# A change to a kernel

A Trainium2 kernel in Tile. Each change is traced through the code before it is run; then its result is given, and at the end why.

## The inputs

From the reference program:

~~~python
D_MODEL = 1024
BATCH = 1
SEQ = 1024
DEPTH = 2
GRID_W = 64
NUM_MIXERS = 2
HEAD_DIM = 64
MIX_WIDTH = D_MODEL
A_HEADS = MIX_WIDTH // HEAD_DIM
A_WIN_ROWS = 8
A_WIN_COLS = 16
B_Q_HEADS = MIX_WIDTH // HEAD_DIM
B_KV_HEADS = 4
B_QBLK = 128
ROPE_THETA = 10000.0
ROPE_SECTION = HEAD_DIM // 2
PLE_DIM = 256
NORM_EPS = 1e-6
kernel_name = "hybrid_natten_gqa_axial_rope_encoder"
_drawn_inputs = setup_inputs
def setup_inputs(seed: int = 0) -> dict:
    key = jax.random.key(seed)
    ks = jax.random.split(key, 16)
    n_a = (DEPTH + NUM_MIXERS - 1) // NUM_MIXERS
    n_b = DEPTH // NUM_MIXERS
    kv_w = B_KV_HEADS * HEAD_DIM
    b_in_w = 2 * MIX_WIDTH + 2 * kv_w
    nrm = lambda k, shape, fan: jax.random.normal(k, shape, jnp.float32) * (fan ** -0.5)
    gain = lambda k, shape: 1.0 + 0.05 * jax.random.normal(k, shape, jnp.float32)
    return {
        "x": jax.random.normal(ks[0], (BATCH, SEQ, D_MODEL), jnp.float32),
        "p": jax.random.normal(ks[1], (DEPTH, BATCH, SEQ, PLE_DIM), jnp.float32),
        "norm_g": gain(ks[2], (DEPTH, D_MODEL)),
        "a_w_in": nrm(ks[3], (n_a, D_MODEL, 4 * MIX_WIDTH), D_MODEL),
        "a_rpb": 0.1 * jax.random.normal(ks[4], (n_a, A_HEADS, 2 * A_WIN_ROWS - 1, 2 * A_WIN_COLS - 1), jnp.float32),
        "a_w_out": nrm(ks[5], (n_a, MIX_WIDTH, D_MODEL), MIX_WIDTH),
        "b_w_in": nrm(ks[6], (n_b, D_MODEL, b_in_w), D_MODEL),
        "b_q_norm": gain(ks[7], (n_b, HEAD_DIM)),
        "b_k_norm": gain(ks[8], (n_b, HEAD_DIM)),
        "b_w_out": nrm(ks[9], (n_b, MIX_WIDTH, D_MODEL), MIX_WIDTH),
        "ple_norm_g": gain(ks[10], (DEPTH, D_MODEL)),
        "ple_w_gate": nrm(ks[11], (DEPTH, D_MODEL, D_MODEL), D_MODEL),
        "ple_w_proj": nrm(ks[12], (DEPTH, PLE_DIM, D_MODEL), PLE_DIM),
        "final_norm_g": gain(ks[13], (D_MODEL,)),
    }
def setup_inputs(seed=0):
    import zlib
    import numpy as np
    out = dict(_drawn_inputs(seed))
    spreads = {}
    factors = {'norm_g': 7.064, 'a_rpb': 8.0, 'b_q_norm': 8.0, 'b_k_norm': 8.0, 'ple_norm_g': 122.44}
    for name, (base, spread) in spreads.items():
        noise = np.random.default_rng([zlib.crc32(name.encode()), seed]).standard_normal(out[name].shape)
        drawn = base * np.exp(spread * noise) if base else spread * noise
        out[name] = __import__('jax').numpy.asarray(drawn.astype(out[name].dtype))
    for name, factor in factors.items():
        out[name] = (out[name] * factor).astype(out[name].dtype)
    return out
~~~

## The kernel

This version passes the check below. Parts that the changes do not touch are left out, as marked.

~~~python
import math
from contextlib import ExitStack
import numpy as np
import concourse.bass as bass
import concourse.tile as tile
from concourse import mybir
from concourse._compat import with_exitstack
from concourse.masks import make_identity
F32 = mybir.dt.float32
F32R = mybir.dt.float32r
BF16 = mybir.dt.bfloat16
I32 = mybir.dt.int32
AF = mybir.ActivationFunctionType
ALU = mybir.AluOpType
AX = mybir.AxisListType
PSUM = bass.MemoryType.PSUM
DRAM = bass.MemoryType.DRAM
NT = 8
KC = 8
D = 1024
HD = 64
NH = 16
EPS = 1e-6
BIG = 1e30
POOL1 = 4
POOL2 = 4
# ... lines 27 to 32 stand in the diff
        names += [("av", q, u) for u in range(2)]
    names += [("aqk", h) for h in range(16)]
    names += [("ag", p) for p in range(8)]
    for g in range(4):
        names += [("bq", g, u) for u in range(2)]
    for i in range(2):
        names += [("bkv", i, u) for u in range(2)]
    names += [("bg", p) for p in range(8)]
    for l in range(2):
        for hf in range(2):
# ... lines 43 to 52 left out
def lay_out(inp):
    g = {k: np.asarray(v) for k, v in inp.items()}
    W = np.empty((len(UNIT), 128, 1024), np.float32)
    def put(keys, cols, per):
        blk = cols.reshape(cols.shape[0] // 128, 128, -1).transpose(1, 0, 2)
        for u, key in enumerate(keys):
            W[UNIT[key]] = blk[:, u * per:(u + 1) * per].reshape(128, -1)
    aq, ak, av, ag = np.split(g["a_w_in"][0], 4, axis=1)
    for h in range(16):
        s = slice(h * HD, (h + 1) * HD)
        put([("aqk", h)], np.concatenate([aq[:, s], ak[:, s]], axis=1), 8)
# ... lines 64 to 66 left out
    bq, bk, bv, bg = bw[:, :1024], bw[:, 1024:1280], bw[:, 1280:1536], bw[:, 1536:]
    for p in range(8):
        s = slice(p * 128, (p + 1) * 128)
        put([("ag", p)], ag[:, s], 8)
        put([("bg", p)], bg[:, s], 8)
# ... lines 72 to 77 left out
        for hf in range(2):
# ... lines 79 to 90 left out
    rs = np.clip(r - 4, 0, 8)
# ... lines 92 to 112 left out
def trunk(ctx, tc, x, wts, rpb, gains, hgains, mask, rope, out):
# ... lines 114 to 116 left out
    wp1 = ctx.enter_context(tc.tile_pool(name="wp1", bufs=POOL1))
# ... lines 118 to 129 left out
    class Weights:
        def __init__(self):
            self.q = []
            self.staged = 0
            self.split = 0
            self.st = {}
            self.live = {0: 0, 1: 0, 2: 0, 3: 0}
            self.cap = {0: 99, 1: POOL1, 2: 0, 3: 0}
            self.alloc = {1: lambda: [wp1.tile([128, 1024], F32R, name=f"w{c}1") for c in "hl"]}
            self.clock = 0
            self.tiles = {}
            self.hold = None
            self.free_ht = False
            self.age = 3
            self.lag = 3
            self.last = -9
# ... lines 146 to 160 left out
        def pump(self, force=False):
            self.clock += 1
            self.stage(force)
            if self.split >= self.staged:
                return
            key, pid = self.q[self.split]
            if self.live[pid] >= self.cap[pid] or not (force or self.clock - self.st[key][1] >= self.age):
                return
            s, _ = self.st.pop(key)
            if key[0] == "y":
                t = key[2]
                s = s[:, :896].rearrange("p (k c) -> p k c", c=128)
                act.activation(HTh[:, t, 0:7], s, AF.Copy)
                dve.tensor_tensor(HTl[:, t, 0:7], s, HTh[:, t, 0:7], ALU.subtract)
                self.tiles[key] = (None, None, 0)
            else:
                hi, lo = self.alloc[pid]()
                act.activation(hi, s, AF.Copy)
                pool.tensor_tensor(lo, s, hi, ALU.subtract)
                self.tiles[key] = (hi, lo, pid)
                self.live[pid] += 1
            self.split += 1
            self.last = self.clock
        def get(self, key):
            while key not in self.tiles:
                n = self.split
                self.pump(True)
                assert self.split > n, ("no room for", key, self.q[self.split], self.live)
            return self.tiles[key][:2]
        def done(self, *keys):
            for key in keys:
                _, _, pid = self.tiles.pop(key)
                self.live[pid] -= 1
    WQ = Weights()
    WQ.hold = ("bg", 0)
    q = WQ.q
    q += [(("av", 0, 0), 1), (("av", 0, 1), 1), (("aqk", 0), 1)]
    for h in range(16):
        if h % 2 == 0:
            q.append((("ag", h // 2), 1))
        if h < 15:
            q.append((("aqk", h + 1), 1))
# ... lines 203 to 213 left out
    tail_units(0)
    q += [(("bkv", 0, 0), 1), (("bkv", 0, 1), 1), (("bq", 0, 0), 1), (("bq", 0, 1), 1), (("bg", 0), 1)]
    for gi in range(4):
        if gi > 0:
            q.append((("bg", 2 * gi), 1))
        if gi == 1:
            q += [(("bkv", 1, u), 1) for u in range(2)]
        if gi < 3:
# ... lines 222 to 249 stand in the diff
        spent = done = 0.0
# ... lines 251 to 257 stand in the diff
                d = dense.pop(0)
                d[0]()
                spent += d[1]
                if d[2]:
# ... lines 262 to 268 stand in the diff
        st = {}
        items = []
        for k0, k1 in chunks(KC, kstep):
            def f(k0=k0, k1=k1):
                if k0 == 0:
                    st["ps"] = alloc()
                wh, wl = WQ.get(key)
                rh = HTh[:, 4 * hf:4 * hf + 4]
                rl = HTl[:, 4 * hf:4 * hf + 4]
                for k in range(k0, k1):
                    c = slice(k * 128, (k + 1) * 128)
                    split3(st["ps"], wh[:, c], wl[:, c], rh[:, :, k, :], rl[:, :, k, :], k == 0, k == KC - 1)
                if k1 == KC:
                    if release:
                        WQ.done(*release)
                    evac(st["ps"])
            items.append((f, 650.0 * (k1 - k0), k1 == KC))
        return items
    def proj_N(keys, t, ncol, alloc, evac, release=(), kstep=4):
        st = {}
        items = []
        per = 1024 // ncol
        nk = per * len(keys)
        for k0, k1 in chunks(nk, kstep):
            def f(k0=k0, k1=k1):
                if k0 == 0:
                    st["ps"] = alloc()
                for k in range(k0, k1):
                    wh, wl = WQ.get(keys[k // per])
                    c = slice((k % per) * ncol, (k % per + 1) * ncol)
                    split3(st["ps"], HTh[:, t, k, :], HTl[:, t, k, :], wh[:, c], wl[:, c], k == 0, k == nk - 1)
                if k1 == nk:
                    if release:
                        WQ.done(*release)
                    evac(st["ps"])
            items.append((f, 3 * (ncol / 2.4 + 3) * (k1 - k0), k1 == nk))
        return items
# ... lines 306 to 311 left out
    def norms(sb, stat, n, xns, xts, gt, eng):
        wk = sb.tile([128, 8], F32, name="wkn", bufs=2)
        dve.tensor_scalar(stat[:, 2:2 + n], stat[:, 0:n], 1.0 / D, EPS, op0=ALU.mult, op1=ALU.add)
        rsqrt(stat[:, 4:4 + n], stat[:, 2:2 + n], wk)
        for i in range(n):
            r = stat[:, 4 + i:5 + i]
            if eng[i]:
                dve.scalar_tensor_tensor(xns[i], xts[i], r, gt, op0=ALU.mult, op1=ALU.mult)
            else:
                act.activation(xns[i], xts[i], AF.Copy, scale=r)
                pool.tensor_tensor(xns[i], xns[i], gt, ALU.mult)
    def to_ht(pt, t, xn, cs=(0, 1)):
        for c in cs:
# ... lines 325 to 327 left out
            act.activation(HTh[:, t, 4 * c:4 * c + 4], ps, AF.Copy)
            dve.tensor_tensor(HTl[:, t, 4 * c:4 * c + 4], ps, HTh[:, t, 4 * c:4 * c + 4], ALU.subtract)
    def head_end(sb, h, hf, rs, Ops, ylive, layer, gg):
        pair = h // 2
        b = (h % 2) * 64
        if h % 2 == 0:
            Y = sb.tile([128, 512], F32, name="Y", bufs=2)
            rb = sb.tile([128, 512], F32, name="rb", bufs=2)
            ylive[pair, hf] = (Y, rb)
        Y, rb = ylive[pair, hf]
        rinv = sb.tile([128, 4], F32, name="rinv", bufs=2)
        dve.reciprocal(rinv, rs)
# ... lines 340 to 348 stand in the diff
        del ylive[pair, hf]
        def fin_last():
            dve.tensor_tensor(Y, Y, G, ALU.mult)
            dve.tensor_tensor(Y, Y, rb, ALU.mult)
            y3 = Y.rearrange("p (t c) -> p t c", t=4)
            ts = slice(4 * hf, 4 * hf + 4)
            act.activation(HTh[:, ts, 7, :], y3, AF.Copy)
            dve.tensor_tensor(HTl[:, ts, 7, :], y3, HTh[:, ts, 7, :], ALU.subtract)
        def fin():
            pool.tensor_tensor(Y, Y, G, ALU.mult)
            pool.tensor_tensor(Y, Y, rb, ALU.mult)
            sync.dma_start(yD[layer][4 * hf:4 * hf + 4, :, pair, :].rearrange("t p c -> p t c"),
                           Y.rearrange("p (t c) -> p t c", t=4))
        return fin_last if pair == 7 else fin
    def gate_items(key, pair, hf, alloc, sb, gg):
        def evac(ps):
            th = sb.tile([128, 512], F32, name="th", bufs=2)
# ... lines 366 to 374 stand in the diff
        for hf in range(2):
            for t in range(NT):
                def f(hf=hf, t=t):
                    ps = alloc()
                    wh, wl = WQ.get(("pp", l, hf))
                    for u in range(2):
                        ph, pl = WQ.get(("pt", l, u))
                        c = slice(u * 512, (u + 1) * 512)
                        s = slice(t * 128, (t + 1) * 128)
                        split3(ps, ph[:, s], pl[:, s], wh[:, c], wl[:, c], u == 0, u == 1)
                    o = sb.tile([128, 512], F32, name="th", bufs=2)
                    act.activation(o, ps, AF.Copy)
                    act.dma_start(ppD[l][t, :, hf * 512:(hf + 1) * 512], o)
                    if t == NT - 1:
                        WQ.done(("pp", l, hf))
                        if hf == 1:
# ... lines 391 to 411 stand in the diff
            one = es.enter_context(tc.tile_pool(name="aone", bufs=1))
            pd = es.enter_context(tc.tile_pool(name="apd", bufs=2, space=PSUM))
            psS = es.enter_context(tc.tile_pool(name="aps", bufs=2, space=PSUM))
            psT = es.enter_context(tc.tile_pool(name="apt", bufs=2, space=PSUM))
            psO = es.enter_context(tc.tile_pool(name="apo", bufs=2, space=PSUM))
            V = one.tile([128, NT, 4, 128], F32R, name="V")
            PTh = one.tile([128, NT * 3, 128], F32R, name="PTh")
            PTl = one.tile([128, NT * 3, 128], F32R, name="PTl")
            MK = one.tile([128, 5, 128], F32, name="MK")
            def dalloc():
# ... lines 422 to 424 left out
            gg, ylive = {}, {}
            QS, KA, KB, TB, RS, SP, OP = {}, {}, {}, {}, {}, {}, {}
            later = Later()
            def v_items(qd, t):
                keys = [("av", qd, 0), ("av", qd, 1)]
                def evac(ps):
                    v = ps.rearrange("p (h d) -> p h d", h=4)
                    act.activation(V[:, t, :, 0:64], v, AF.Copy)
                    dve.tensor_tensor(V[:, t, :, 64:128], v, V[:, t, :, 0:64], ALU.subtract)
                return [d[0] for d in proj_N(keys, t, 256, valloc, evac, release=keys if t == NT - 1 else ())]
            def qk_evac(h, hf):
                def evac(ps):
# ... lines 437 to 441 left out
                    lo, hi = slice(0, 64), slice(64, 128)
                    act.activation(QS[h][lo, s], ps[lo], AF.Copy, scale=-0.125)
                    act.activation(KA[h][hi, s], ps[hi], AF.Copy)
                    act.activation(KA[h][lo, s], ps[hi], AF.Copy)
                    dve.scalar_tensor_tensor(QS[h][hi, s], ps[lo], -0.125, QS[h][lo, s], op0=ALU.mult, op1=ALU.subtract)
                    dve.tensor_tensor(KB[h][hi, s], ps[hi], KA[h][hi, s], ALU.subtract)
                    dve.tensor_copy(KB[h][lo, s], KB[h][hi, s])
                return evac
            def qk_items(h):
                it = []
                for hf in range(2):
                    it += proj_T(("aqk", h), hf, dalloc, qk_evac(h, hf), release=[("aqk", h)] if hf else ())
# ... lines 454 to 465 left out
            def f_S(h, j):
                k0, k1 = near(j)
                n = (k1 - k0 + 1) * 128
                ps = psS.tile([128, 512], F32, name="s")
                qt = QS[h][:, j * 128:(j + 1) * 128]
                ks = slice(k0 * 128, (k1 + 1) * 128)
                mm(ps[:, :n], qt, KA[h][:, ks], True, False)
                mm(ps[:, :n], qt, KB[h][:, ks], False, True)
                if j == 0:
                    RS[h] = sb.tile([128, 8], F32, name="rs", bufs=3)
                    tb = TB[h][:, 2:5:2]
                elif j == NT - 1:
                    tb = TB[h][:, 0:3:2]
                else:
                    tb = TB[h][:, 1:4]
                sp = sb.tile([128, 384], F32, name="sp", bufs=3)
                mn = sb.tile([128, 1], F32, name="mn", bufs=3)
                dve.tensor_tensor_reduce(out=sp[:, :n].rearrange("p (k c) -> p k c", c=128),
                                         in0=ps[:, :n].rearrange("p (k c) -> p k c", c=128), in1=tb,
                                         scale=1.0, scalar=1e38, op0=ALU.add, op1=ALU.min, accum_out=mn)
                SP[h, j] = (sp, mn)
            def f_E(h, j):
                k0, k1 = near(j)
                n = (k1 - k0 + 1) * 128
                sp, mn = SP[h, j]
                act.activation(sp[:, :n], sp[:, :n], AF.Exp, bias=mn, scale=-1.0, accum_out=RS[h][:, j:j + 1])
# ... lines 492 to 523 left out
            with ExitStack() as e2:
                ini = e2.enter_context(tc.tile_pool(name="ini", bufs=1))
                X, ss, wk = {}, {}, {}
# ... lines 527 to 530 left out
                wk = ini.tile([128, 24], F32, name="wki")
                def load(t):
                    X[t] = ini.tile([128, D], F32, name="X", bufs=7)
# ... lines 534 to 539 left out
                def scale(t):
# ... lines 541 to 566 left out
                vs = [v_items(0, t) for t in range(NT)]
# ... lines 568 to 593 left out
            sb = es.enter_context(tc.tile_pool(name="asb", bufs=2))
            WQ.alloc[3] = lambda: [qkp.tile([128, 1024], F32R, name=n) for n in ("KA", "KB")]
            def open3():
                WQ.cap[3] = 1
            table(0)
            f_S(0, 0)
            f_E(0, 0)
            f_S(0, 1)
            steps = [(h, j) for h in range(NH) for j in range(NT)]
            def av_and_v(h, kb):
                fs = [(lambda: f_AV(h, kb), CA[4])]
                if h % 4 == 3 and h < NH - 1:
                    fs += [(f, 0.0) for f in v_items(h // 4 + 1, kb)]
                return fs
            for h in range(NH):
                att = []
                for j in range(NT):
                    n = h * NT + j
                    def head(h=h, j=j):
                        later.tick()
                        if j == 1 and h + 1 < NH:
                            table(h + 1)
                    att.append((head, CA[0]))
                    att.append((lambda h=h, j=j: f_T(h, j), CA[1]))
                    if n + 1 < len(steps):
                        att.append((lambda n=n: f_E(*steps[n + 1]), CA[2]))
                    if n + 2 < len(steps):
                        att.append((lambda n=n: f_S(*steps[n + 2]), CA[3]))
                    if n >= 2:
                        att += av_and_v(*steps[n - 2])
                    if h == 14 and j == 7:
                        att.append((open3, 0.0))
                if h == NH - 1:
                    att += [(lambda: f_AV(NH - 1, NT - 2), CA[4]), (lambda: f_AV(NH - 1, NT - 1), CA[4])]
                dense = []
                if h < NH - 1:
                    dense += qk_items(h + 1)
                p = h // 2
                if h < 14:
                    dense += gate_items("ag", p, h % 2, dalloc, sb, gg)
                elif h == 14:
                    dense += gate_items("ag", 7, 0, dalloc, sb, gg) + gate_items("ag", 7, 1, dalloc, sb, gg)
                else:
# ... lines 637 to 647 stand in the diff
            sb = es.enter_context(tc.tile_pool(name="bsb", bufs=2))
            pd = es.enter_context(tc.tile_pool(name="bpd", bufs=1, space=PSUM))
            psS = es.enter_context(tc.tile_pool(name="bps", bufs=2, space=PSUM))
            psT = es.enter_context(tc.tile_pool(name="bpt", bufs=2, space=PSUM))
            psO = es.enter_context(tc.tile_pool(name="bpo", bufs=1, space=PSUM))
            PTh = one.tile([128, NT, 256], F32R, name="PTh")
            PTl = one.tile([128, NT, 256], F32R, name="PTl")
            def dalloc():
                return pd.tile([128, 512], F32, name="d")
            gg, ylive = {}, {}
            KA, KB, V, QT, QST, P, RS, OP = {}, {}, {}, {}, {}, {}, {}, {}
            later = Later()
            pro = [False, 0]
            def qalloc():
                pro[1] += 1
                if pro[0] and pro[1] % 2:
                    return psO.tile([128, 512], F32, name="o")[:, :256]
# ... lines 665 to 694 stand in the diff
                eng.tensor_tensor(r3, r3, rs[:, :, None].to_broadcast([128, nh, 64]), ALU.mult)
            def q_items(g, eng):
                keys = [("bq", g, 0), ("bq", g, 1)]
                items = []
                st = {}
                for t in range(NT):
# ... lines 701 to 717 stand in the diff
                for t in range(4):
# ... lines 719 to 731 stand in the diff
                st = {}
                for t in range(NT):
                    def evac(ps, t=t):
                        if t == 0:
                            st["raw"] = qtp.tile([128, NT, 128], F32, name="qt")
                            for j in range(2):
# ... lines 738 to 761 stand in the diff
            def q_stack(pair, hf):
                g = pair // 2
                ps = psT.tile([128, 4, 128], F32, name="t")
                c = slice((pair % 2) * 128, (pair % 2) * 128 + 128)
                for t in range(4):
                    pe.transpose(ps[:, t], QT[g, hf][:, t, c], ident)
                raw = sb.tile([128, 512], F32, name="th")
                act.activation(raw, ps.rearrange("p t c -> p (t c)"), AF.Copy)
                for j in range(2):
# ... lines 771 to 777 stand in the diff
            WQ.alloc[3] = lambda: [kp.tile([128, 1024], F32R, name=n) for n in ("KA", "KB")]
            steps = [(2 * p + j, hf, t) for p in range(8) for hf in range(2) for j in range(2) for t in range(4)]
            def f_S(h, hf, t):
                g = h // 4
                ps = psS.tile([128, 1024], F32, name="s")
                qt = QST[h, hf][:, t * 128:(t + 1) * 128]
                for kk, kt in enumerate((KA[g], KB[g])):
                    for c in range(2):
                        mm(ps[:, c * 512:(c + 1) * 512], qt, kt[:, c * 512:(c + 1) * 512], kk == 0, kk == 1)
                if t == 0:
                    RS[h, hf] = sb.tile([128, 4], F32, name="rs", bufs=3)
                mn = sb.tile([128, 1], F32, name="mn", bufs=3)
                dve.tensor_reduce(mn, ps, axis=AX.X, op=ALU.min)
                P[h, hf, t] = (ps, mn)
            def f_E(h, hf, t):
                ps, mn = P[h, hf, t]
                p = sb.tile([128, 1024], F32, name="P")
                act.activation(p, ps, AF.Exp, bias=mn, scale=-1.0, accum_out=RS[h, hf][:, t:t + 1])
                P[h, hf, t] = p
            def f_T(h, hf, t):
                p = P.pop((h, hf, t))
                c = slice((t % 2) * 128, (t % 2) * 128 + 128)
                for b in range(2):
# ... lines 801 to 805 left out
                    act.activation(PTh[:, ks, c], ps, AF.Copy)
                    dve.tensor_tensor(PTl[:, ks, c], ps, PTh[:, ks, c], ALU.subtract)
            def f_AV(h, hf, t):
# ... lines 809 to 811 left out
                for k in range(NT):
                    v = V[h // 4][:, k]
                    mm(o, v, PTh[:, k], t == 1 and k == 0, False)
                    mm(o, v, PTl[:, k], False, t == 3 and k == NT - 1)
                if t == 3:
                    fin = head_end(sb, h, hf, RS[h, hf], OP.pop((h, hf)), ylive, 1, gg)
                    if fin:
                        later.add(3, fin)
            pro[0] = True
            kv, qi = kv_items(0, dve), q_items(0, dve)
            glue = lambda f: (f, 0.0, False)
            pre = kv[:-2] + qi[:6] + kv[-2:-1] + qi[6:10] + kv[-1:] + qi[10:12]
            pre += [glue(lambda: q_stack(0, 0)), glue(lambda: f_S(*steps[0])), glue(lambda: f_E(*steps[0])),
                    glue(lambda: f_S(*steps[1]))]
            pre += qi[12:]
            for hf in range(2):
                pre += gate_items("bg", 0, hf, dalloc, sb, gg)
            for i, d in enumerate(pre):
                if i >= 2 and i % 2 == 0 and pend:
                    to_ht(psT, *pend.pop(0))
# ... lines 832 to 838 stand in the diff
                for n in range(32 * g, 32 * g + 32):
                    h, hf, t = steps[n]
                    att.append((later.tick, CB[0]))
                    if n >= 2 and n % 2 == 0:
                        att.append((lambda n=n: f_AV(*steps[n - 1]), CB[1]))
                    att.append((lambda n=n: f_T(*steps[n]), CB[2]))
                    if n + 1 < len(steps):
                        att.append((lambda n=n: f_E(*steps[n + 1]), CB[3]))
                    if n + 2 < len(steps):
                        att.append((lambda n=n: f_S(*steps[n + 2]), CB[4]))
                    if h % 2 == 1 and t == 0 and n + 4 < len(steps):
                        hn, fn, _ = steps[n + 4]
                        att.append((lambda hn=hn, fn=fn: q_stack(hn // 2, fn), 0.0))
                    if n == 116:
                        att.append((free_ht, 0.0))
                if g == 3:
                    att.append((lambda: f_AV(*steps[-1]), CB[1]))
                def gates(p):
                    return [i for hf in range(2) for i in gate_items("bg", p, hf, dalloc, sb, gg)]
                dense = []
                if g > 0:
                    dense += gates(2 * g)
                if g == 1:
                    dense += kv_items(1, pool)
                if g < 3:
                    qi = q_items(g + 1, pool)
                    dense += qi[:len(qi) // 2] + gates(2 * g + 1) + qi[len(qi) // 2:]
                else:
                    WQ.free_ht = False
# ... lines 868 to 873 stand in the diff
        with ExitStack() as es:
            one = es.enter_context(tc.tile_pool(name="done", bufs=1))
            sb = es.enter_context(tc.tile_pool(name="dsb", bufs=2))
            ps_d = es.enter_context(tc.tile_pool(name="dps", bufs=4, space=PSUM))
            ps_t = es.enter_context(tc.tile_pool(name="dpt", bufs=4, space=PSUM))
            wp2 = es.enter_context(tc.tile_pool(name=f"wp2{l}", bufs=POOL2))
            X = [one.tile([128, D], F32, name=f"X{t}") for t in range(NT)]
            WQ.alloc[2] = lambda: [wp2.tile([128, 1024], F32R, name=f"w{c}2") for c in "hl"]
            WQ.cap[2] = POOL2
            for t in range(NT):
                WQ.get(("y", l, t))
            for u in range(4):
                WQ.get(("out", l, 0, u))
            xs = x if l == 0 else xD
            for t in range(NT):
                sync.dma_start(X[t], xs[t])
# ... lines 890 to 892 left out
            def alloc():
                return ps_d.tile([128, 512], F32, name="d")
# ... lines 895 to 899 left out
            def pend_ht():
                clock[0] += 1
                if pend and pend[0][0] <= clock[0]:
                    to_ht(ps_t, *pend.pop(0)[1:])
            for kind in ("out", "ple"):
                for hf in range(2):
                    cs = slice(hf * 512, (hf + 1) * 512)
                    keys = [(kind, l, hf, u) for u in range(4)]
                    parts = []
                    for t in range(NT):
                        def evac(ps, t=t):
                            xt = X[t][:, cs]
                            if kind == "out":
                                dve.tensor_tensor(xt, ps, xt, ALU.add)
                                return
                            th = sb.tile([128, 512], F32, name="th")
                            act.activation(th, ps, AF.Tanh, scale=0.5)
                            dve.scalar_tensor_tensor(th, th, 1.0, PP.pop(t), op0=ALU.add, op1=ALU.mult)
                            dve.scalar_tensor_tensor(xt, th, 0.5, xt, op0=ALU.mult, op1=ALU.add)
                        parts.append([d[0] for d in proj_N(keys, t, 512, alloc, evac, kstep=4,
                                                           release=keys if t == NT - 1 else ())])
# ... lines 921 to 944 left out
                            stat = sb.tile([128, 8], F32, name="ss", bufs=3)
# ... lines 946 to 987 left out
def kernel(**inputs):
# ... lines 989 to 992 left out
    aps = [nc.dram_tensor(f"in_{n}", arrays[n].shape, mybir.dt.from_np(arrays[n].dtype), kind="ExternalInput").ap()
           for n in NAMES]
    aps.append(nc.dram_tensor("out", (NT, 128, D), F32, kind="ExternalOutput").ap())
# ... lines 996 to 999 left out
~~~

## The check

Each version is built for the chip and then run in the instruction-level simulator with its race detector on. The run must end, and the outputs must be finite and agree with the reference within bounds. A version can fail by a data race, a semaphore race, a deadlock, NaN or inf, wrong values, a read of memory that it has not written, or a refusal by the build. The simulator fills memory that was never written with NaN and refuses most reads of bytes that still belong to an earlier tile. Tile gives a tile its slot at its first write; tiles of one tag take their slots in the order in which the code first writes them, while other ready work may be reordered; a deadlock over slots is found when the kernel is built. The race detector takes semaphore waits and drains, with what follows from them, as order. Queue order serves between TensorE's matmuls and transposes, except in the row-tile case below; on another engine it does not order a compute instruction's write after an earlier compute instruction's read, whatever the distance. It also counts as data races, when nothing orders them, two engines on one PSUM bank and 32-partition quadrant, reads included; two matmuls from different row tiles of one tiling mode into one bank and quadrant; and two Pool instructions in which different Q7 cores both read or both write the same 16 partitions, the cores being counted from each operand's start partition. A wait on an engine's compute instruction covers its earlier compute instructions. Most reads of SBUF or PSUM bytes last written under another tensor's name are refused, padding included.

## Change 1, to the kernel above

~~~diff
--- before.py
+++ after.py
@@ -27,6 +27,8 @@
 ROOM = 0.0
 CA = (1.0, 1.0, 1.0, 1.0, 1.0)
 CB = (1.0, 1.0, 1.0, 1.0, 1.0)
+GP = 1
+DG, DR, DQ, DM, DY, NP = 2, 2, 2, 1, 1, 4
 def weight_units():
     names = []
     for q in range(4):
@@ -222,28 +224,52 @@
             q += [(("bq", gi + 1, u), 1) for u in range(2)]
         q.append((("bg", 2 * gi + 1), 1))
     tail_units(1)
+    class Later:
+        def __init__(self):
+            self.l = []
+        def add(self, n, f):
+            self.l.append([n, f])
+        def tick(self):
+            for e in list(self.l):
+                e[0] -= 1
+                if e[0] <= 0:
+                    self.l.remove(e)
+                    e[1]()
+        def flush(self):
+            for e in self.l:
+                e[1]()
+            self.l = []
+    post = Later()
     def mm(ps, a, b, first, last):
         pe.matmul(ps, a, b, start=first, stop=last, skip_group_check=True)
     def split3(ps, ah, al, bh, bl, first, last):
         mm(ps, ah, bh, first, False)
         mm(ps, ah, bl, False, False)
         mm(ps, al, bh, False, last)
-    def rsqrt(dst, ms, wk):
+    def rsqrt_ops(dst, ms, wk):
         n = dst.shape[1]
         mi = ms.bitcast(I32)
         y, a, h = wk[:, 0:n], wk[:, n:2 * n], wk[:, 2 * n:3 * n]
         yi = y.bitcast(I32)
-        dve.tensor_scalar(yi, mi, 1, None, op0=ALU.logical_shift_right)
-        dve.tensor_scalar(yi, yi, -1, 0x5F3759DF, op0=ALU.mult, op1=ALU.add)
-        dve.tensor_scalar(h, ms, -0.5, None, op0=ALU.mult)
+        ops = [lambda: dve.tensor_scalar(yi, mi, 1, None, op0=ALU.logical_shift_right),
+               lambda: dve.tensor_scalar(yi, yi, -1, 0x5F3759DF, op0=ALU.mult, op1=ALU.add),
+               lambda: dve.tensor_scalar(h, ms, -0.5, None, op0=ALU.mult)]
         for i in range(3):
-            dve.tensor_tensor(a, y, y, ALU.mult)
-            dve.tensor_tensor(a, a, h, ALU.mult)
-            dve.scalar_tensor_tensor(dst if i == 2 else y, a, 1.5, y, op0=ALU.add, op1=ALU.mult)
+            to = dst if i == 2 else y
+            ops += [lambda: dve.tensor_tensor(a, y, y, ALU.mult),
+                    lambda: dve.tensor_tensor(a, a, h, ALU.mult),
+                    lambda to=to: dve.scalar_tensor_tensor(to, a, 1.5, y, op0=ALU.add, op1=ALU.mult)]
+        return ops
+    def rsqrt(dst, ms, wk):
+        for f in rsqrt_ops(dst, ms, wk):
+            f()
+    def pulse():
+        WQ.pump()
+        post.tick()
     def mix(att, dense, lead=0, room=0.0):
         for f, _, _ in dense[:lead]:
             f()
-            WQ.pump()
+            pulse()
         dense = list(dense[lead:])
         total = sum(d[1] for d in dense)
         span = sum(c for _, c in att)
@@ -251,7 +277,7 @@
         since = 1e9
         for f, c in att:
             f()
-            WQ.pump()
+            pulse()
             done += c
             since += c
             while dense and since >= room and spent < total * done / span - 1e-6:
@@ -262,7 +288,7 @@
                     since = 0.0
         for d in dense:
             d[0]()
-            WQ.pump()
+            pulse()
     def chunks(n, size):
         return [(i, min(i + size, n)) for i in range(0, n, size)]
     def proj_T(key, hf, alloc, evac, release=(), kstep=2):
@@ -340,9 +366,9 @@
         rD = dram.tile([4, 128], F32, name="rD", bufs=4)
         sync.dma_start(rD.rearrange("j p -> p j"), rinv)
         sync.dma_start(rb[b:b + 64], bass.AP(tensor=rD.tensor, offset=rD.offset, ap=[[0, 64], [1, 512]]))
-        T = sb.tile([128, 512], F32, name="th", bufs=2)
-        act.activation(T[0:64], Ops[64:128], AF.Copy, scale=0.5)
-        dve.scalar_tensor_tensor(Y[b:b + 64], Ops[0:64], 0.5, T[0:64], op0=ALU.mult, op1=ALU.add)
+        yh = Y[b:b + 64]
+        act.activation(yh, Ops[64:128], AF.Copy, scale=0.5)
+        post.add(DY, lambda: dve.scalar_tensor_tensor(yh, Ops[0:64], 0.5, yh, op0=ALU.mult, op1=ALU.add))
         if h % 2 == 0:
             return None
         G = gg.pop((pair, hf))
@@ -366,9 +392,14 @@
             G = sb.tile([128, 512], F32, name="G", bufs=3)
             act.activation(G, ps, AF.Copy)
             act.activation(th, G, AF.Tanh, scale=0.5)
-            pool.tensor_tensor(th, th, G, ALU.mult)
-            pool.tensor_tensor(G, th, G, ALU.add)
             gg[pair, hf] = G
+            def fold():
+                if GP:
+                    pool.tensor_tensor(th, th, G, ALU.mult)
+                    pool.tensor_tensor(G, th, G, ALU.add)
+                else:
+                    dve.scalar_tensor_tensor(G, th, 1.0, G, op0=ALU.add, op1=ALU.mult)
+            post.add(0 if GP else DG, fold)
         return proj_T((key, pair), hf, alloc, evac, release=[(key, pair)] if hf else ())
     def pp_items(l, alloc, sb):
         items = []
@@ -391,21 +422,6 @@
                             WQ.done(("pt", l, 0), ("pt", l, 1))
                 items.append((f, 1300.0, True))
         return items
-    class Later:
-        def __init__(self):
-            self.l = []
-        def add(self, n, f):
-            self.l.append([n, f])
-        def tick(self):
-            for e in list(self.l):
-                e[0] -= 1
-                if e[0] <= 0:
-                    self.l.remove(e)
-                    e[1]()
-        def flush(self):
-            for e in self.l:
-                e[1]()
-            self.l = []
     def mixer_a():
         with ExitStack() as es:
             qkp = es.enter_context(tc.tile_pool(name="qkp", bufs=2))
@@ -637,11 +653,12 @@
                     WQ.free_ht = True
                     dense += pp_items(0, dalloc, sb)
                 mix(att, dense, 4 if h == 0 else 0)
+            post.flush()
             later.flush()
             WQ.cap[3] = 0
     def mixer_b(pend):
         with ExitStack() as es:
-            qtp = es.enter_context(tc.tile_pool(name="qtp", bufs=4))
+            qtp = es.enter_context(tc.tile_pool(name="qtp", bufs=3))
             vp = es.enter_context(tc.tile_pool(name="vp", bufs=3))
             kp = es.enter_context(tc.tile_pool(name="kp", bufs=3))
             one = es.enter_context(tc.tile_pool(name="bone", bufs=1))
@@ -665,30 +682,40 @@
                 return pd.tile([128, 512], F32, name="d")[:, :256]
             def rope_in(dst, raw, tab, eng):
                 nh = raw.shape[1] // 64
-                t1 = sb.tile([128, 256], F32, name="t1", bufs=1)[:, :nh * 64]
                 t2 = sb.tile([128, 256], F32, name="t2", bufs=1)[:, :nh * 64]
                 def v(a):
                     return a.rearrange("p (h g s f) -> p h g s f", h=nh, g=2, s=2)
                 def tb(i, s):
                     w = tab[:, i].rearrange("p (g s f) -> p g s f", g=2, s=2)[:, None, :, s]
                     return w.to_broadcast([128, nh, 2, 16])
-                eng.tensor_tensor(t1.rearrange("p (h d) -> p h d", h=nh), raw.rearrange("p (h d) -> p h d", h=nh),
-                                  tab[:, 0][:, None].to_broadcast([128, nh, 64]), ALU.mult)
                 for s in range(2):
                     eng.tensor_tensor(v(t2)[:, :, :, s], v(raw)[:, :, :, 1 - s], tb(1, s), ALU.mult)
-                eng.tensor_tensor(dst, t1, t2, ALU.add)
+                eng.tensor_tensor(dst.rearrange("p (h d) -> p h d", h=nh), raw.rearrange("p (h d) -> p h d", h=nh),
+                                  tab[:, 0][:, None].to_broadcast([128, nh, 64]), ALU.mult)
+                eng.tensor_tensor(dst, dst, t2, ALU.add)
             def load_tab(kind, t):
-                tab = sb.tile([128, 2, 64], F32, name="tab", bufs=1)
+                tab = sb.tile([128, 2, 64], F32, name="tab", bufs=2)
                 sync.dma_start(tab, ropeD[kind, t])
                 return tab
             def sumsq(ps, nh, ss):
-                t1 = sb.tile([128, 256], F32, name="t2", bufs=1)[:, :nh * 64]
+                t1 = sb.tile([128, 256], F32, name="t1", bufs=1)[:, :nh * 64]
                 act.activation(t1, ps, AF.Square)
-                dve.reduce_sum(ss, t1.rearrange("p (h d) -> p h d", h=nh), axis=AX.X)
-            def finish_norm(raw, ss, n, eng):
-                wk = sb.tile([128, 48], F32, name="wk", bufs=1)
-                dve.tensor_scalar(ss, ss, 1.0 / HD, EPS, op0=ALU.mult, op1=ALU.add)
-                rsqrt(ss, ss, wk)
+                return lambda: dve.reduce_sum(ss, t1.rearrange("p (h d) -> p h d", h=nh), axis=AX.X)
+            def normed(t):
+                n = 4 if pro[0] else 8
+                return range(t + 1 - n, t + 1) if (t + 1) % n == 0 else ()
+            def finish_norm(ss, tiles, eng):
+                wk = sb.tile([128, 96], F32, name="wk", bufs=1)
+                ops = [lambda: dve.tensor_scalar(ss, ss, 1.0 / HD, EPS, op0=ALU.mult, op1=ALU.add)]
+                ops += rsqrt_ops(ss, ss, wk)
+                per = -(-len(ops) // (2 if pro[0] else NP))
+                at = DR
+                for i in range(0, len(ops), per):
+                    post.add(at, lambda i=i: [f() for f in ops[i:i + per]])
+                    at += 1
+                for raw, rs in tiles:
+                    post.add(at, lambda raw=raw, rs=rs: scale_tile(raw, rs, eng))
+                    at += 0 if pro[0] else 1
             def scale_tile(raw, rs, eng):
                 nh = rs.shape[1]
                 r3 = raw.rearrange("p (h d) -> p h d", h=nh)
@@ -701,17 +728,24 @@
                     def evac(ps, t=t):
                         if t % 4 == 0:
                             QT[g, t // 4] = qtp.tile([128, 4, 256], F32, name="qt")
-                            st["ss"] = sb.tile([128, 16], F32, name="ss")
-                        tab = load_tab(0, t)
+                        if t == 0:
+                            st["ss"] = sb.tile([128, 32], F32, name="ss")
+                        tab = st.pop("tab")
                         raw = QT[g, t // 4][:, t % 4]
                         act.activation(raw, ps, AF.Copy)
-                        sumsq(raw, 4, st["ss"][:, 4 * (t % 4):4 * (t % 4) + 4])
-                        rope_in(raw, raw, tab, eng)
-                        if t % 4 == 3:
-                            finish_norm(None, st["ss"], 16, eng)
-                            for i in range(4):
-                                scale_tile(QT[g, t // 4][:, i], st["ss"][:, 4 * i:4 * i + 4], eng)
-                    items += proj_N(keys, t, 256, qalloc, evac, release=keys if t == NT - 1 else ())
+                        red = sumsq(raw, 4, st["ss"][:, 4 * t:4 * t + 4])
+                        def rot():
+                            red()
+                            rope_in(raw, raw, tab, eng)
+                        post.add(DR, rot)
+                        us = normed(t)
+                        if us:
+                            finish_norm(st["ss"][:, 4 * us[0]:4 * t + 4],
+                                        [(QT[g, u // 4][:, u % 4], st["ss"][:, 4 * u:4 * u + 4]) for u in us], eng)
+                    def alloc(t=t):
+                        st["tab"] = load_tab(0, t)
+                        return qalloc()
+                    items += proj_N(keys, t, 256, alloc, evac, release=keys if t == NT - 1 else ())
                 return items
             def k_stack(i, raw, hf):
                 ps = psT.tile([128, 4, 128], F32, name="t")
@@ -719,13 +753,17 @@
                     pe.transpose(ps[:, t], raw[:, 4 * hf + t], ident)
                 s = slice(hf * 512, (hf + 1) * 512)
                 pf = ps.rearrange("p t c -> p (t c)")
+                kr = sb.tile([128, 512], F32, name="th")
+                act.activation(kr, pf, AF.Copy)
                 for j in range(2):
                     own, oth = slice(64 * j, 64 * j + 64), slice(64 - 64 * j, 128 - 64 * j)
                     ka, kb = KA[2 * i + j], KB[2 * i + j]
-                    act.activation(ka[own, s], pf[own], AF.Copy)
-                    act.activation(ka[oth, s], pf[own], AF.Copy)
-                    dve.tensor_tensor(kb[own, s], pf[own], ka[own, s], ALU.subtract)
-                    dve.tensor_copy(kb[oth, s], kb[own, s])
+                    act.activation(ka[own, s], kr[own], AF.Copy)
+                    act.activation(ka[oth, s], kr[own], AF.Copy)
+                    def lo(own=own, oth=oth, ka=ka, kb=kb):
+                        dve.tensor_tensor(kb[own, s], kr[own], ka[own, s], ALU.subtract)
+                        dve.tensor_tensor(kb[oth, s], kr[own], ka[own, s], ALU.subtract)
+                    post.add(DQ + j, lo)
             def kv_items(i, eng):
                 keys = [("bkv", i, 0), ("bkv", i, 1)]
                 items = []
@@ -738,24 +776,32 @@
                                 V[2 * i + j] = vp.tile([128, NT, 128], F32R, name="V")
                                 KA[2 * i + j] = kp.tile([128, 1024], F32R, name="KA")
                                 KB[2 * i + j] = kp.tile([128, 1024], F32R, name="KB")
-                        if t % 4 == 0:
-                            st["ss"] = sb.tile([128, 8], F32, name="ss")
-                        tab = load_tab(1, t)
+                            st["ss"] = sb.tile([128, 32], F32, name="ss")[:, :16]
+                        tab = st.pop("tab")
                         raw = st["raw"]
                         kv = sb.tile([128, 512], F32, name="th")[:, :256]
                         act.activation(kv, ps, AF.Copy)
-                        sumsq(kv[:, :128], 2, st["ss"][:, 2 * (t % 4):2 * (t % 4) + 2])
+                        red = sumsq(kv[:, :128], 2, st["ss"][:, 2 * t:2 * t + 2])
+                        vs = []
                         for j in range(2):
                             v = V[2 * i + j][:, t]
                             c = kv[:, 128 + 64 * j:192 + 64 * j]
                             act.activation(v[:, :64], c, AF.Copy)
-                            eng.tensor_tensor(v[:, 64:], c, v[:, :64], ALU.subtract)
-                        rope_in(raw[:, t], kv[:, :128], tab, eng)
-                        if t % 4 == 3:
-                            finish_norm(None, st["ss"], 8, eng)
-                            for u in range(4):
-                                scale_tile(raw[:, t - 3 + u], st["ss"][:, 2 * u:2 * u + 2], eng)
-                    items += proj_N(keys, t, 256, qalloc, evac, release=keys if t == NT - 1 else ())
+                            vs.append((v, c))
+                        def rot():
+                            red()
+                            rope_in(raw[:, t], kv[:, :128], tab, eng)
+                            for v, c in vs:
+                                eng.tensor_tensor(v[:, 64:], c, v[:, :64], ALU.subtract)
+                        post.add(DR, rot)
+                        us = normed(t)
+                        if us:
+                            finish_norm(st["ss"][:, 2 * us[0]:2 * t + 2],
+                                        [(raw[:, u], st["ss"][:, 2 * u:2 * u + 2]) for u in us], eng)
+                    def alloc(t=t):
+                        st["tab"] = load_tab(1, t)
+                        return qalloc()
+                    items += proj_N(keys, t, 256, alloc, evac, release=keys if t == NT - 1 else ())
                 for hf in range(2):
                     items.append((lambda hf=hf: k_stack(i, st["raw"], hf), 450.0, False))
                 return items
@@ -771,7 +817,7 @@
                     own, oth = slice(64 * j, 64 * j + 64), slice(64 - 64 * j, 128 - 64 * j)
                     qs = sb.tile([128, 512], F32R, name="QS", bufs=3)
                     act.activation(qs[own], raw[own], AF.Copy)
-                    dve.tensor_tensor(qs[oth], raw[own], qs[own], ALU.subtract)
+                    post.add(DQ, lambda qs=qs, own=own, oth=oth: dve.tensor_tensor(qs[oth], raw[own], qs[own], ALU.subtract))
                     QST[2 * pair + j, hf] = qs
             def free_ht():
                 WQ.free_ht = True
@@ -832,7 +878,7 @@
                 if not pend:
                     WQ.hold = None
                 d[0]()
-                WQ.pump()
+                pulse()
             pro[0] = False
             for g in range(4):
                 att = []
@@ -868,6 +914,7 @@
                     WQ.cap[3] = 2
                     dense += gates(2 * g + 1) + pp_items(1, dalloc, sb)
                 mix(att, dense, room=ROOM)
+            post.flush()
             later.flush()
             WQ.cap[3] = 0
     def dense_phase(l):
~~~

### Trace

1. The hunks, in order.
- Constants: `GP=1`, `DG, DR, DQ, DM, DY, NP = 2, 2, 2, 1, 1, 4`.
- `Later` moves up; new queue `post`; `rsqrt_ops` returns 12 closures; `pulse()` is `WQ.pump()` plus `post.tick()`.
- `mix`: three `WQ.pump()` calls become `pulse()`.
- `head_end`: the "th" tile `T` goes; ScalarE writes `yh`; the DVE add is deferred by `DY`.
- `gate_items`: the two Pool ops on `th`, `G` are deferred by 0.
- `post.flush()` ends `mixer_a`; `qtp` (tag "qt") goes from 4 to 3 slots.
- `rope_in` loses `t1`; "tab" gets 2 slots; `sumsq` uses tag "t1" with a deferred reduce; `wk` is 96 wide; norm ops and `scale_tile` are deferred; `normed` groups 4 or 8 tiles.
- `q_items`, `kv_items`: `tab` is loaded in `alloc`; "ss" is [128,32]; `rot` is deferred by `DR`.
- `k_stack`: PSUM is copied to `kr` ("th"); `kb` writes are deferred by `DQ + j`.
- `q_stack`: the `qs[oth]` write is deferred by `DQ`.
- The `mixer_b` prologue calls `pulse()`; `post.flush()` ends `mixer_b`.

2. When a deferred closure is emitted. `tick` does `e[0] -= 1` and fires at `<= 0`. An entry added with count n in item i is ticked by the pulse after item i, so it is emitted after item i+n−1 (after item i for n=0). Tile derives dependencies from the order in which accesses are traced. A reader traced before the closure is therefore not made to wait for it.

3. `head_end`. ScalarE reads `Ops[64:128]` and writes `yh`. The DVE op follows at the next pulse with one PSUM input and one SBUF input, and it depends on the ScalarE op through `yh`. The Trainium skill (VectorE: DVE Perf Modes) says the back end compares start partitions of SBUF inputs; only `yh` is in SBUF. With `psO` at one slot in `mixer_b`, the add is traced before the next `f_AV`. `fin` runs 3 `later` ticks afterwards, so `Y` is complete by then.

4. Gate `fold`. It is emitted at the next pulse, while `G` is first read in `fin`. The `th` slot is held for one pulse out of two slots, which forms no cycle.

5. Norm and rope. `wk` needs 3n columns and n is at most 32, so 96 fits exactly. `h` is taken from `ms` before `dst` (the same `ss`) is overwritten by the last op. In `rope_in(raw, raw, ...)`, both halves of `t2` are computed before `dst` is overwritten. In the prologue the Square into "t1" (one slot) happens at item i, `red()` after i+1, and the next Square at i+2. `tab` for t+1 loads at item i+1 while `tab` for t is unread, which the second slot covers. SBUF: `qtp` gives back 4096 bytes per partition; "tab" adds 512, `wk` 192, "ss" 128, so the total shrinks.

6. Prologue indices. `proj_N` has `per=4`, `nk=8`, `kstep=4`, so two items per t. `kv[:-2]` is 0–15 and `qi[:6]` is 16–21. `k_stack` hf 0 is 22, `qi[6:10]` is 23–26, `k_stack` hf 1 is 27 and `qi[10:12]` is 28–29. `q_stack(0, 0)` is 30, `f_S(steps[0])` 31, `f_E` 32, `f_S(steps[1])` 33.
With `pro[0]` set there are 13 ops, `per=7`, counts 2 and 3, and scales at count 4.
- Is K scaled before its transposes? The evac for t=7 is item 15, and its scales are emitted after 18, ahead of 22.
- Is Q tiles 0–3 scaled before `q_stack`? The evac for t=3 is item 24; `rot` follows 25 and the scales follow 27, ahead of 30.
- Is `KB` written before `f_S`? `lo` from item 27 is emitted after 28 and 29, ahead of 31. Both its SBUF inputs start at `own`, so the operands are legal.

7. `q_stack` against the first `f_S`. Item 30 writes only `act.activation(qs[own], raw[own], AF.Copy)` and queues `post.add(DQ, ... dve.tensor_tensor(qs[oth], raw[own], qs[own], ALU.subtract))` with count 2. The loop body is `d[0]()` then one `pulse()`, so the count is 1 after item 30. Item 31 is `f_S(0, 0, 0)`: `qt = QST[h, hf][:, t * 128:(t + 1) * 128]`, all 128 partitions, fed to `mm(ps[...], qt, kt[...], ...)`. For head 0, j=0, `own` is 0:64 and `oth` is 64:128. Does anything write partitions 64–127 of this "QS" tile before item 31? The only writer is the queued subtract, emitted by the pulse after 31. Tile sees a read and then a write, and orders the subtract after the matmuls. The four matmuls of step 0 read `qs[64:128, 0:128]` unwritten, on every schedule. The pool `bsb` opens after the pools of `mixer_a` and the first dense phase have closed, so these bytes most likely carry an earlier tile's data, and such a read is refused. The addresses are not printed.

8. The same deferral in the main loop. `q_stack` at step n (n=4, 12, ..., 116) serves step n+4, whose `f_S` is traced in iteration n+2. About eight pulses lie between, more than 2. Only the prologue instance is exposed.

9. Q scaling outside the prologue. `normed` now groups 8 tiles, so all scales for group g+1 are queued at the evac of t=7, with counts 6 to 13 (four op groups at 2–5). That evac is the last dense item, traced near n=31 for g=0. `q_stack(2, 0)` is traced at n=28 (h=3, t=0) and transposes `QT[1, 0]` before any `scale_tile` on it. The bytes are written but unnormalised, and this repeats at n=60 and n=92: finite wrong scores.

10. K scaling at g=1. Dense cost is about 63,800 over a span of 144, or 443 per pulse. `k_stack` hf 0 follows the t=7 evac (cost about 1316) by roughly three pulses, and hf 1 by one more. The scales need 6 to 13 pulses. `KA[2]`, `KA[3]` are thus built from unscaled keys, another value error.

11. "qt" with 3 slots. The prologue holds `raw`, `QT[0,0]`, `QT[0,1]`. `QT[1,0]` takes `raw`'s slot, free since item 27. `QT[1,1]` (near n=21) needs `QT[0,0]`, last read at n=12. At g=1 `raw` takes the slot freed at n=20. `QT[2,0]` needs `raw`, whose last scale depends on nothing later. `QT[2,1]` follows n=44, and `QT[3,1]` near n=88 follows n=76. No cycle is found.

12. Weighing. No refusal or slot deadlock shows in the printed lines, and layer 0 keeps its results. The first fault met is step 7: the first score matmul of `mixer_b` reads the unwritten half of the "QS" tile, certain on every schedule. The unscaled Q and K of steps 9 and 10 come later and would only show as wrong values. The forecast is a refused read of memory not yet written.

Verdict before the run: it reads memory that it has not written, or goes out of bounds (chance of passing: 2 in 100).

### Result

The version read memory that it had not written, or went out of bounds.

~~~text
RuntimeError: Attempt to read data for sbuf tensor QS_7754 (id: 819) accessed memory that's potentially conflicting with
  - wh2_6458 (line 928, id: 690)
~~~

## Trying a fix

Step 7 found it: `QS_7754` (id 819) is read before its queued `qs[oth]` subtract; `wh2_6458` (line 928, id 690) owned those bytes. The prologue needs count 0. Steps 9 and 10 also hold: norm four tiles at a time and flush before the second `k_stack`.

~~~diff
--- before.py
+++ after.py
@@ -703,5 +703,5 @@
                 return lambda: dve.reduce_sum(ss, t1.rearrange("p (h d) -> p h d", h=nh), axis=AX.X)
             def normed(t):
-                n = 4 if pro[0] else 8
+                n = 4
                 return range(t + 1 - n, t + 1) if (t + 1) % n == 0 else ()
             def finish_norm(ss, tiles, eng):
@@ -749,4 +749,6 @@
                 return items
             def k_stack(i, raw, hf):
+                if hf:
+                    post.flush()
                 ps = psT.tile([128, 4, 128], F32, name="t")
                 for t in range(4):
@@ -818,5 +820,5 @@
                     qs = sb.tile([128, 512], F32R, name="QS", bufs=3)
                     act.activation(qs[own], raw[own], AF.Copy)
-                    post.add(DQ, lambda qs=qs, own=own, oth=oth: dve.tensor_tensor(qs[oth], raw[own], qs[own], ALU.subtract))
+                    post.add(0 if pro[0] else DQ, lambda qs=qs, own=own, oth=oth: dve.tensor_tensor(qs[oth], raw[own], qs[own], ALU.subtract))
                     QST[2 * pair + j, hf] = qs
             def free_ht():
~~~

Count 0 emits both subtracts after item 30, before `f_S` at 31. Groups of four put Q scales at counts 6 to 9, ahead of every `q_stack`; the flush keeps insertion order, so norms precede scales and the second K transposes. No tile grows. The remaining risk is a new slot cycle, or a race in the deferred work that the early stop hid. Chance of passing: 85 in 100.

The patched version passed the check.

The run confirms that the patched version passes; it was not run on a chip. The patch cures the fault. It gives up the deferral of the prologue's "QS" subtracts, the groups of eight, and, at each second `k_stack`, the delay of whatever is queued. "Q scales at counts 6 to 9" fails in the prologue, where the count is 4. The `normed` and flush hunks were not tested alone.

## Why change 1 failed

The deciding rule comes from the check: most reads of SBUF or PSUM bytes last written under another tensor's name are refused. Before the change, the subtract was traced inside `q_stack`, so the first `f_S` depended on both halves of its tile.

A chip would be harmed (not run): the code shows those matmuls multiplying leftover weight values into the scores of head 0's first 128 queries.

The trace in hindsight. The forecast was right. Step 7 decided it, with the real cause; its guess that the bytes held an earlier tile's data rested on unprinted addresses, and the message settles that. Step 3 leaned on left-out lines: the `o` allocation in `f_AV`. Step 4 is wrong that `G` is first read in `fin`: the `AF.Tanh` activation and `fold` read it earlier, and both are traced after its write. Step 11 exchanges two releases. By the printed costs `QT[2,0]` is first written near n=49, so it can take the slot of `QT[1,0]`, last read at n=44, and does not need the slot of `raw`; that one is left for `QT[2,1]`.

Step 10 holds in "about 63,800" and "443 per pulse": 32 projection items at 1316, two at 450 and 16 gate items at 1300, over a span of 144. The value errors of steps 9 and 10 were never run alone; the patched version mends both by groups of four and a flush. The runs show that the build accepted three "qt" slots.

To carry over. When a tile's write is deferred through a countdown queue, count the ticks between the queuing call and the first traced reader at every call site. Prologue lists that place producer and consumer back to back need this count as much as the steady loop.
